# Bidirectional state-space layer with convolution and pooling branches and gated FFN

A Trainium2 kernel in Tile, and a series of changes to it. Each change is traced through the code, then its result is given.

The kernel sweeps four chunks of 512 tokens forward: it projects each with split F32R operands on the tensor engine, runs a forward state scan, and stores convolution and pooling branches into DRAM scratch such as `br` and `yac{c}`. It then walks the chunks backward with a second scan, an output mix and a gated feed-forward network whose down-projection ends the kernel. Python generators (`merge`, `side`), advanced by calls such as `tick`, interleave these stages, so the number of `next` calls decides the order in which the code writes its instructions. Dependencies on SBUF, PSUM and scratch tiles follow that written order. Slots are shared by tag, with several one-slot tags (`win`) and one-bank PSUM pools (`cc`, `lo`).

## The inputs

The reference program's inputs, by name, type and shape:

~~~text
x: float32 [1, 2048, 1024]
c: float32 [1, 1024]
ctx: float32 [1, 256, 1024]
c_ctx: float32 [1024]
w_mod: float32 [1, 1024, 6144]
b_mod: float32 [1, 6144]
w_in: float32 [1, 1024, 2320]
conv_dw_w: float32 [1, 31, 256]
conv_dw_b: float32 [1, 256]
conv_ln_g: float32 [1, 256]
conv_ln_b: float32 [1, 256]
conv_pw_w: float32 [1, 256, 256]
conv_pw_b: float32 [1, 256]
ssm_conv_w: float32 [1, 2, 4, 1024]
ssm_conv_b: float32 [1, 2, 1024]
ssm_dt_bias: float32 [1, 2, 8]
ssm_A_log: float32 [1, 2, 8]
ssm_D: float32 [1, 2, 8]
ssm_norm_g: float32 [1, 512]
pool_w: float32 [1, 4, 64, 64]
pool_scale: float32 [1, 256]
w_out: float32 [1, 1024, 1024]
ln1_g: float32 [1, 1024]
ln1_b: float32 [1, 1024]
w_up: float32 [1, 1024, 5632]
ffn_dw_w: float32 [1, 3, 3, 2816]
ffn_dw_b: float32 [1, 2816]
w_down: float32 [1, 2816, 1024]
ln2_g: float32 [1, 1024]
ln2_b: float32 [1, 1024]
~~~

## The kernel

This version passes the check below. Parts that the changes do not touch are left out, as marked.

~~~python
from contextlib import ExitStack
import concourse.bass as bass
import concourse.tile as tile
from concourse import mybir
from concourse.masks import make_identity
F32 = mybir.dt.float32
F32R = mybir.dt.float32r
AL = mybir.AluOpType
AF = mybir.ActivationFunctionType
PSUM = bass.MemoryType.PSUM
P = 128
SEQ = 2048
CTX = 256
D = 1024
KD = D // P
DSSM = 512
DFF = 2816
NF = DFF // P
CH = 512
NCH = SEQ // CH
NSUB = CH // P
HEADS = 8
TAPS = 31
ALPHA = 2.0 ** 0.25
LN_EPS = 1e-5
RMS_EPS = 1e-5
GW = 64
SB = 2
CUT = 704
YB = 3
LAG = TAPS // 2
COLS = [
# ... lines 33 to 36 left out
COFF = {}
# ... lines 38 to 41 left out
NCOL = _o
class Kern:
    def __init__(self, tc, t, scratch):
        self.tc, self.nc, self.t, self.s = tc, tc.nc, t, scratch
    def run(self):
        tc, t = self.tc, self.t
        with ExitStack() as es:
            self.cp = es.enter_context(tc.tile_pool(name="cp", bufs=1))
            self.wp = es.enter_context(tc.tile_pool(name="wp", bufs=2))
            self.lp = es.enter_context(tc.tile_pool(name="lp", bufs=2))
            ea, eb = ExitStack(), ExitStack()
            self.banks(ea, (("mm", 3), ("cc", 1), ("si", 1), ("so", 2), ("lo", 1)))
            self.consts()
            self.cbs = ExitStack()
            e1, e2, e3, e4, e5 = (ExitStack() for _ in range(5))
            self.sp = e1.enter_context(tc.tile_pool(name="sp", bufs=2, side="right"))
            self.ssd_consts()
            self.pc = e5.enter_context(tc.tile_pool(name="pc", bufs=2, side="right"))
            self.mod_first()
            self.p1 = e4.enter_context(tc.tile_pool(name="p1", bufs=2))
            e7 = ExitStack()
            self.ph = e7.enter_context(tc.tile_pool(name="ph", bufs=12))
            self.sd = [self.p1, self.p1]
            tail, side = self.sweep1()
            e5.close()
            e7.close()
            self.p2 = e2.enter_context(self.right("p2"))
            self.ngr = self.row(self.p2, t["norm_row"], "ngr")
            cat = [None] * 8
            with self.right("ss") as self.sd[1]:
                for _ in self.merge(tail, self.bwd(NCH - 1, cat, NSUB), side):
                    pass
            e4.close()
            ea.close()
            self.banks(eb, (("mm", 3), ("cv", 2), ("si", 1), ("so", 1), ("lo", 1)))
            self.p3 = e3.enter_context(tc.tile_pool(name="p3", bufs=2, reuse_waits="tile"))
            for _ in self.mix(NCH - 1, cat):
                pass
            self.ffn_pre()
            hs = self.ffn_h2(NCH - 1)
            for c in reversed(range(1, NCH)):
                side = self.back(c - 1)
                for f, _ in enumerate(self.ffn_up(c, hs)):
                    next(side, None)
                    if c == NCH - 1 or f % 2:
                        next(side, None)
                for _ in side:
                    pass
                hs = self.ffn_h2(c - 1)
            e2.close()
            e1.close()
            self.pd = es.enter_context(tc.tile_pool(name="pd", bufs=1, side="right", reuse_waits="tile"))
            wd = []
            for f, _ in enumerate(self.ffn_up(0, hs)):
                if f % 2:
                    wd.append(self.down_w(0, f // 2))
            e3.close()
            eb.close()
            self.dn = es.enter_context(tc.tile_pool(name="dn", bufs=8, space=PSUM, reuse_waits="tile"))
            self.p4 = es.enter_context(tc.tile_pool(name="p4", bufs=2, reuse_waits="tile"))
            self.ffn_rows()
            self.ffn_down(wd)
    def right(self, name):
        return self.tc.tile_pool(name=name, bufs=2, side="right", reuse_waits="tile")
    def merge(self, *gens):
        gens = list(gens)
        while gens:
            for g in list(gens):
                if next(g, gens) is gens:
                    gens.remove(g)
            yield
    def banks(self, es, what):
        for n, b in what:
            setattr(self, n, es.enter_context(self.tc.tile_pool(name=n, bufs=b, space=PSUM, reuse_waits="tile")))
    def bank(self, pool, name):
        return pool.tile([P, 512], F32, tag="b", name=name)
    def col(self, n, i):
        return self.cols[:, COFF[n] + i : COFF[n] + i + 1]
    def split(self, src, hi, lo):
        nc = self.nc
        nc.scalar.activation(hi, src, AF.Copy)
        nc.gpsimd.tensor_tensor(lo, src, hi.bitcast(F32), AL.subtract)
    def load_w(self, src, name):
        w = self.wp.tile([P, 1024], F32, tag="wraw", name=f"wr_{name}")
        hi = self.wp.tile([P, 1024], F32R, tag="whi", name=f"wh_{name}", bufs=3)
        lo = self.wp.tile([P, 1024], F32R, tag="wlo", name=f"wl_{name}", bufs=3)
        self.nc.sync.dma_start(w.rearrange("p (k t) -> p k t", k=2) if len(src.shape) == 3 else w, src)
        self.split(w, hi, lo)
        return hi, lo
    def mm3(self, out, a, b, first, last):
        nc = self.nc
        nc.tensor.matmul(out, a[0], b[0], start=first, stop=False)
        nc.tensor.matmul(out, a[0], b[1], start=False, stop=False)
        nc.tensor.matmul(out, a[1], b[0], start=False, stop=last)
    def rstd(self, out, var, pool, n, name, scale=1.0, eps=LN_EPS, np_=P):
        nc = self.nc
        v = pool.tile([P, n], F32, tag=f"rv{n}", name=f"rv_{name}")[:np_]
        nc.vector.tensor_scalar(v, var, scale, eps, AL.mult, AL.add)
        r = pool.tile([P, n], F32, tag=f"rr{n}", name=f"rr_{name}")[:np_]
        nc.gpsimd.tensor_tensor(r, v, self.mhalf[:np_, 0:1].to_broadcast([np_, n]), AL.pow)
        q = pool.tile([P, n], F32, tag=f"rq{n}", name=f"rq_{name}")[:np_]
        nc.vector.tensor_tensor(q, r, r, AL.mult)
        nc.vector.tensor_tensor(q, q, v, AL.mult)
        nc.vector.tensor_scalar(q, q, -0.5, 1.5, AL.mult, AL.add)
        nc.vector.tensor_tensor(out, r, q, AL.mult)
    def consts(self):
        nc, cp, t = self.nc, self.cp, self.t
        self.cols = cp.tile([P, NCOL], F32, name="cols")
        nc.sync.dma_start(self.cols, t["cols"])
        self.ident = cp.tile([P, P], F32, name="ident")
        make_identity(nc, self.ident)
        self.mhalf = cp.tile([P, 1], F32, name="mhalf")
        nc.gpsimd.memset(self.mhalf, -0.5)
        self.modc = cp.tile([P, 16, 2], F32, name="modc")
        self.modc2 = cp.tile([P, 32], F32, name="modc2")
        self.h2s = cp.tile([P, 8], F32, name="h2s")
        self.h2b = cp.tile([P, 8], F32, name="h2b")
        self.s = dict(self.s)
    def ssd_consts(self):
        nc, sp, t = self.nc, self.sp, self.t
        one = dict(bufs=1)
        self.tri = sp.tile([P, 2, P], F32, name="tri", **one)
        self.ones = sp.tile([P, P], F32, name="ones", **one)
# ... lines 165 to 168 left out
        self.drow = sp.tile([P, 2, 8], F32, name="drow", **one)
        nc.sync.dma_start(self.drow, t["d_rows"].unsqueeze(0).to_broadcast([P, 2, 8]))
        self.dtb = sp.tile([P, 16], F32, name="dtb", **one)
        nc.sync.dma_start(self.dtb, t["dt_rows"][0:1, :].to_broadcast([P, 16]))
        self.Arow = sp.tile([P, 16], F32, name="Arow", **one)
# ... lines 174 to 178 left out
    def mod_first(self):
        nc, tc, cp, t = self.nc, self.tc, self.cp, self.t
        self.scol = cp.tile([P, 8, 2], F32, name="scol")
# ... lines 182 to 184 left out
        with tc.tile_pool(name="pm", bufs=2) as pm:
            for q in range(2):
                js = slice(4 * q, 4 * q + 4)
                bank = self.bank(self.mm, f"mod{q}")
                acc = [pm.tile([P, 512], F32, tag=f"ma{m}", name=f"ma{q}_{m}", bufs=1) for m in range(2)]
                for k in range(KD):
                    w = pm.tile([P, 1024], F32, tag="wm", name=f"wm{q}_{k}", bufs=8)
                    nc.sync.dma_start(w, t["w_mod"][q, k])
                    nc.tensor.matmul(bank[0:2, :], self.scol[:, k, :], w[:, 512:1024], start=(k == 0), stop=(k == KD - 1))
                    for m in range(2):
                        sk = self.scol[:, k, m : m + 1]
                        if k == 0:
                            nc.vector.tensor_scalar(acc[m], w[:, 0:512], sk, 0.0, AL.mult, AL.add)
                        else:
                            nc.vector.scalar_tensor_tensor(acc[m], w[:, 0:512], sk, acc[m], AL.mult, AL.add)
                row = pm.tile([2, 512], F32, tag="mrow", name=f"mrow{q}")
                nc.scalar.activation(row, bank[0:2, :], AF.Copy)
                tp = self.bank(self.si, f"modT{q}")
                for j in range(4):
                    nc.tensor.transpose(tp[:, 2 * j : 2 * j + 2], row[:, j * P : (j + 1) * P], self.ident[0:2, 0:2])
                    for m in range(2):
                        o = 8 + 4 * j + 2 * m
                        nc.tensor.matmul(tp[:, o : o + 2], acc[m][:, j * P : (j + 1) * P], self.ones[:, 0:2], start=True, stop=True)
                bq = [bm[:, g, js].unsqueeze(2).to_broadcast([P, 4, 2]) for g in range(2)]
                nc.vector.tensor_tensor(mc[:, 0, js, :], tp[:, 8:24].rearrange("p (j m b) -> p j m b", m=2, b=2)[:, :, :, 0], bq[0], AL.add)
                nc.vector.scalar_tensor_tensor(mc[:, 1, js, :], tp[:, 0:8].rearrange("p (j m) -> p j m", m=2), 1.0, bq[1], AL.add, AL.add)
    def mod_half(self, q):
        nc, t, p1 = self.nc, self.t, self.p1
        acc = self.bank(self.lo, f"macp{q}")
        tot = self.p1.tile([P, 512], F32, tag="c31", name=f"macc{q}", bufs=3)
        for k in range(KD):
            w = self.p1.tile([P, 512], F32, tag="c31", name=f"wm2_{q}_{k}", bufs=3)
            nc.sync.dma_start(w, t["w_mod2"][q, k])
            sk = self.scol[:, k, 0:1]
            if k == 0:
                nc.vector.tensor_scalar(acc, w, sk, 0.0, AL.mult, AL.add)
            else:
                nc.vector.scalar_tensor_tensor(tot if k == KD - 1 else acc, w, sk, acc, AL.mult, AL.add)
        ps = self.bank(self.lo, f"modp{q}")
        for j in range(4):
            nc.tensor.matmul(ps[:, 2 * j : 2 * j + 2], tot[:, j * P : (j + 1) * P], self.ones[:, 0:2], start=True, stop=True)
        nc.vector.tensor_tensor(
            self.modc2[:, 4 * q : 4 * q + 4], ps[:, 0:8].rearrange("p (j m) -> p j m", m=2)[:, :, 0],
            self.cols[:, COFF["bmod"] + 16 + 4 * q : COFF["bmod"] + 20 + 4 * q], AL.add)
    def mod_finish(self):
        nc = self.nc
        s1 = self.modc2[:, 16:24]
        nc.vector.tensor_scalar(s1, s1, 1.0, 1.0, AL.mult, AL.add)
        g1 = self.cols[:, COFF["ln1_g"] : COFF["ln1_g"] + 8]
        b1 = self.cols[:, COFF["ln1_b"] : COFF["ln1_b"] + 8]
        nc.vector.tensor_tensor(self.h2s, s1, g1, AL.mult)
        nc.vector.tensor_tensor(self.h2b, s1, b1, AL.mult)
        nc.vector.tensor_tensor(self.h2b, self.h2b, self.modc2[:, 8:16], AL.add)
        self.g1a = self.cp.tile([P, 8], F32, name="g1a")
        nc.vector.tensor_scalar(self.g1a, self.modc2[:, 0:8], 1.0 / ALPHA, 0.0, AL.mult, AL.add)
        for r, o in ((1, 24),):
            tp = self.bank(self.mm, f"grT{r}")
            nc.tensor.transpose(tp[0:8, 0:P], self.modc2[:, o : o + 8], self.ident)
            gr = self.p1.tile([8, P], F32, tag="grow", name=f"grow{r}", bufs=1)
            nc.vector.tensor_copy(gr, tp[0:8, 0:P])
            nc.sync.dma_start(self.s[f"g{r + 1}"][0].rearrange("(a b) -> a b", b=P), gr)
    def make_h(self, src, n, m, name):
        nc, p1 = self.nc, self.p1
        hs = []
        for k in range(KD):
            x = self.pc.tile([P, 512], F32, tag="xr", name=f"x_{name}_{k}", bufs=3)
            nc.sync.dma_start(x[:, :n], src(k))
            hi = self.ph.tile([P, 512], F32R, tag="hhi", name=f"hhi_{name}_{k}", bufs=8)
            lo = self.ph.tile([P, 512], F32R, tag="hlo", name=f"hlo_{name}_{k}", bufs=8)
            nc.scalar.activation(x[:, :n], x[:, :n], AF.Identity, bias=self.modc[:, k, m : m + 1], scale=self.modc[:, 8 + k, m : m + 1])
            self.split(x[:, :n], hi[:, :n], lo[:, :n])
            hs.append((hi, lo))
        return hs
    def proj(self, w, hs, n, name, order=tuple(range(KD))):
        ps = self.bank(self.mm, f"ps_{name}")
        for k in order:
            a = [v[:, k * P : (k + 1) * P] for v in w]
            self.mm3(ps[:, :n], a, [v[:, :n] for v in hs[k]], k == order[0], k == order[-1])
        return ps
    def conv4(self, out, raw, lo, n, d, j, name):
        nc = self.nc
        acc = self.pc.tile([P, 515], F32, tag="cacc", name=f"ca_{name}", bufs=3)
        base = COFF["sc_w"] + (d * 8 + j) * 4
        for k in range(4):
            off = lo + (k if d == 0 else 3 - k)
            wk = self.cols[:, base + k : base + k + 1]
            if k == 0:
                nc.scalar.activation(acc[:, :n], raw[:, off : off + n], AF.Identity, bias=self.col("sc_b", d * 8 + j), scale=wk)
            else:
                nc.vector.scalar_tensor_tensor(acc[:, :n], raw[:, off : off + n], wk, acc[:, :n], AL.mult, AL.add)
        nc.scalar.activation(out, acc[:, :n], AF.Silu)
    def dt_path(self, hs, n, key, name):
        nc, sp = self.nc, self.sp
# ... lines 278 to 281 left out
        raw = self.p1.tile([40, 512], F32, tag="dtraw", name=f"dtr_{name}", bufs=1)
# ... lines 283 to 287 left out
        def tl(tag, cols=64, bufs=1):
            return (self.p1 if tag[2] == "_" else sp).tile([P, cols], F32, tag=tag, name=f"{tag}_{name}", bufs=bufs)
        x, e, q, s_, s2 = tl("dt_x"), tl("dt_e"), tl("dt_q"), tl("dt_s"), tl("dt_s2")
        V = nc.vector
# ... lines 292 to 312 left out
        def v4(v):
            return v.rearrange("p (d s h) -> p d s h", d=2, s=ns)
# ... lines 315 to 327 left out
        exf = sp.tile([P, 3, w], F32, tag=f"ex{key}", name=f"ex_{name}", bufs=1)
# ... lines 329 to 337 left out
        rows = self.p1.tile([32, 2, P], F32, tag="arows", name=f"ar_{name}", bufs=1)
        V.tensor_copy(rows[0:nh], cps[0:nh, 256:512].rearrange("p (d l) -> p d l", d=2))
        return rows
    def ssd_in(self, d, key, s, ui, off, want_y, name):
# ... lines 342 to 344 left out
        def hb(v):
            return v.unsqueeze(2).to_broadcast([P, 8, 64])
        def h3(v):
            return v.rearrange("p (h e) -> p h e", h=8)
        r = {}
        if want_y:
            E = self.sd[d].tile([P, 8, P], F32, tag="E", name=f"E_{name}", bufs=SB)
# ... lines 352 to 361 left out
        btm = self.sd[d].tile([P, 256], F32, tag="btm", name=f"btm_{name}", bufs=SB)
        nc.scalar.activation(btm, bps[:, 0:256], AF.Copy)
        if want_y:
            gtm = self.sd[d].tile([P, 2, P], F32, tag="gtm", name=f"gtm_{name}", bufs=2)
# ... lines 366 to 372 left out
        xde = self.sd[d].tile([P, 512], F32, tag="xde", name=f"xde_{name}", bufs=SB)
        nc.vector.tensor_tensor(h3(xde), h3(xps), hb(ex[:, 2, d, s, :]), AL.mult)
        if want_y:
            xdt = self.sd[d].tile([P, 512], F32, tag="xdt", name=f"xdt_{name}", bufs=SB)
            nc.vector.tensor_tensor(h3(xdt), h3(xps), hb(dt[:, d, s, :]), AL.mult)
            xD = self.sd[d].tile([P, 512], F32, tag="xD", name=f"xD_{name}", bufs=SB)
# ... lines 379 to 384 left out
    def ssd_out(self, d, key, s, r, name):
        nc, sp = self.nc, self.sp
        dt, cum, ex = self.acol[key]
        def hb(v):
            return v.unsqueeze(2).to_broadcast([P, 8, 64])
        def h3(v):
            return v.rearrange("p (h e) -> p h e", h=8)
# ... lines 392 to 395 left out
        new = (sp if d else self.p1).tile([P, 512], F32, tag=f"state{d}", name=f"state_{name}")
# ... lines 397 to 407 left out
        y = self.sd[d].tile([P, 512], F32, tag="y", name=f"y_{name}", bufs=NSUB if d else 2)
# ... lines 409 to 415 left out
    def ctx_part(self):
# ... lines 417 to 420 left out
        for j in range(6):
            ps = self.proj(self.load_w(t["w_x"][j], f"cx{j}"), hs, n, f"cx{j}")
            raw = self.pc.tile([P, 518], F32, tag="raw", name=f"raw_cx{j}", bufs=3)
# ... lines 424 to 426 left out
            f = self.p1.tile([P, 512], F32, tag="uf", name=f"uf_cx{j}", bufs=8)
            self.conv4(f[:, :n], raw, 0, n, 0, j, f"cxf{j}")
            self.conv4(f[:, n : 2 * n], raw, 3, n, 1, j, f"cxb{j}")
            uf.append(f)
        self.dt_path(hs, n, "x", "ctx")
        for i in range(2):
# ... lines 433 to 435 left out
    def sweep1(self):
        nc, t, p1 = self.nc, self.t, self.p1
        wd = self.pc.tile([P, 512], F32, tag="xr", name="wd_raw", bufs=3)[:, 0:320].rearrange("p (k c) -> p k c", k=8)
        nc.sync.dma_start(wd, t["w_dt"])
        hi = p1.tile([P, 8, 40], F32R, name="wd_hi", bufs=1)
        lo = p1.tile([P, 8, 40], F32R, name="wd_lo", bufs=1)
        self.split(wd, hi, lo)
        self.wdt = (hi, lo)
        self.pw = self.sp.tile([P, 2, 256], F32, name="pw", bufs=1)
        nc.sync.dma_start(self.pw, t["conv_pw_w"].rearrange("(k p) c -> p k c", p=P))
        self.plw = self.sp.tile([P, 2, P], F32, name="plw", bufs=1)
        nc.sync.dma_start(self.plw, t["pool_w"])
        self.pedge = self.sp.tile([P, 2, 16], F32, name="pedge", bufs=1)
        nc.sync.dma_start(self.pedge, t["pool_edge"])
        self.ctx_part()
        self.hal = None
        zero = p1.tile([P, LAG], F32, name="zero", bufs=1)
        nc.gpsimd.memset(zero, 0.0)
        for q in range(4):
            for o in (0, LAG + SEQ):
                nc.sync.dma_start(self.s["br"][q, :, o : o + LAG], zero)
        side = self.mods()
        for c in range(NCH):
            side = self.chunk(c, side)
        return side
    def mods(self):
        for q in range(8):
            self.mod_half(q)
            yield
        self.mod_finish()
    def scan_fwd(self, c, uf):
        ins = {}
        def fwd(s):
            ins[s] = self.ssd_in(0, c, s, uf, s * P, True, f"f{c}_{s}")
        def out(s):
            y = self.ssd_out(0, c, s, ins[s], f"f{c}_{s}")
            self.nc.sync.dma_start(self.s[f"yf{c}"][s * P : (s + 1) * P, :], y)
        fwd(0)
        yield
        for s in range(NSUB):
            if s + 1 < NSUB:
                fwd(s + 1)
                yield
            out(s)
            yield
    def chunk(self, c, side):
        nc, t, p1 = self.nc, self.t, self.p1
        n = CH
        last = c == NCH - 1
        def tick():
            next(side, None)
        hs = self.make_h(lambda k: t["xT"][k, :, c * CH : (c + 1) * CH], n, 0, f"c{c}")
        rows = self.dt_path(hs, n, c, f"c{c}")
        for d in range(2):
            nc.sync.dma_start(self.s[f"arow{c}"][d].rearrange("s h l -> (s h) l"), rows[:, d, :])
        tick()
        for _ in self.glu(c, hs):
            tick()
        conv = self.branches(c if last else c - 1, p1, self.cc) if c else None
        if c:
            side = self.merge(side, conv, conv)
        for _ in self.ppool(c, hs):
            tick()
        for _ in self.zproj(c, hs):
            tick()
        if c and not last:
            for _ in side:
                pass
        hal = None if last else p1.tile([P, 8, 3], F32, tag="hal", name=f"hal{c}")
        uf = [None] * 8
        for j in (4, 5, 6, 7, 0, 1, 2, 3):
            ps = self.proj(self.load_w(t["w_x"][j], f"x{c}_{j}"), hs, n, f"x{c}_{j}")
            raw = self.pc.tile([P, 518], F32, tag="raw", name=f"raw{c}_{j}", bufs=3)
            if c == 0:
                nc.gpsimd.memset(raw[:, 0:3], 0.0)
            else:
                nc.gpsimd.tensor_copy(raw[:, 0:3], self.hal[:, j, :])
            nc.scalar.activation(raw[:, 3:515], ps, AF.Copy)
            if last:
                nc.gpsimd.memset(raw[:, 515:518], 0.0)
            else:
                nc.gpsimd.tensor_copy(hal[:, j, :], raw[:, 512:515])
            f = self.p1.tile([P, 512], F32, tag="uf", name=f"uf{c}_{j}", bufs=8)
            self.conv4(f, raw, 0, n, 0, j, f"f{c}_{j}")
            uf[j] = f
            b = self.pc.tile([P, 515], F32, tag="ubc", name=f"ub{c}_{j}", bufs=2)
            i0 = 3 if c == 0 else 0
            m = 515 - i0 if last else 512 - i0
            self.conv4(b[:, :m], raw, i0, m, 1, j, f"b{c}_{j}")
            t0 = c * CH - 3 + i0
            nc.sync.dma_start(self.s["ub"][j, :, t0 : t0 + m], b[:, :m])
            if c == 0:
                tick()
        self.hal = hal
        if c == 0:
            for _ in side:
                pass
        scan = self.scan_fwd(c, uf)
        return (scan, conv) if last else scan
    def glu(self, c, hs):
        nc, t, p1, n = self.nc, self.t, self.p1, CH
        gl = p1.tile([P, 2, CH], F32, tag="gl", name=f"gl{c}")
        for j in range(2):
            pg = self.proj(self.load_w(t["w_x"][10 + j], f"g{c}_{j}"), hs, n, f"g{c}_{j}")
            sg = p1.tile([P, 512], F32, tag="z", name=f"sg{c}_{j}")
            yield
            nc.scalar.activation(sg, pg, AF.Tanh, scale=0.5)
            nc.vector.tensor_scalar(sg, sg, 0.5, 0.5, AL.mult, AL.add)
            pv = self.proj(self.load_w(t["w_x"][8 + j], f"a{c}_{j}"), hs, n, f"a{c}_{j}")
            nc.vector.tensor_tensor(gl[:, j, :], pv, sg, AL.mult)
            nc.sync.dma_start(self.s["br"][j, :, LAG + c * CH : LAG + (c + 1) * CH], gl[:, j, :])
            yield
    def ppool(self, c, hs):
        nc, t, p1, n = self.nc, self.t, self.p1, CH
        pb = p1.tile([P, 2, CH], F32, tag="gl", name=f"pb{c}")
        for j in range(2):
            pp = self.proj(self.load_w(t["w_x"][12 + j], f"p{c}_{j}"), hs, n, f"p{c}_{j}")
            nc.scalar.activation(pb[:, j, :], pp, AF.Copy)
            nc.sync.dma_start(self.s["br"][2 + j, :, LAG + c * CH : LAG + (c + 1) * CH], pb[:, j, :])
            yield
    def zproj(self, c, hs):
        nc, t, p1, n = self.nc, self.t, self.p1, CH
        zt = []
        for j in range(4):
            pz = self.proj(self.load_w(t["w_x"][14 + j], f"z{c}_{j}"), hs, n, f"z{c}_{j}")
            z = p1.tile([P, 512], F32, tag="zt", name=f"zt{c}_{j}", bufs=4)
            nc.scalar.activation(z, pz, AF.Copy)
            zt.append(z)
            yield
        for i in range(4):
            tp = self.bank(self.lo, f"zT{c}_{i}")
            for j in range(4):
                nc.tensor.transpose(tp[:, j * P : (j + 1) * P], zt[j][:, i * P : (i + 1) * P], self.ident)
            z = p1.tile([P, 512], F32, tag="z", name=f"zs{c}_{i}", bufs=2)
            nc.scalar.activation(z, tp, AF.Silu)
            nc.sync.dma_start(self.s[f"zs{c}"][i * P : (i + 1) * P, :], z)
            yield
    def branches(self, c, cb, bank):
        nc = self.nc
        t0 = c * CH
        def win(q):
            b = cb.tile([P, 2, CH + 2 * LAG], F32, tag="win", name=f"win{c}_{q}", bufs=1)
            nc.sync.dma_start(b, self.s["br"][2 * q : 2 * q + 2, :, t0 : t0 + CH + 2 * LAG].rearrange("j p t -> p j t"))
            return b
        yield from self.conv_branch(c, cb, win(0), bank)
        b = win(1)
        for j in range(2):
            self.pool_branch(c, cb, b, j)
            yield
    def keep(self, cb, ps, c, q, **kw):
        y = cb.tile([P, 512], F32, tag="cvt", name=f"ya{c}_{q}")
        self.nc.scalar.activation(y, ps, **kw)
        self.nc.sync.dma_start(self.s[f"yac{c}"][q], y)
    def conv_branch(self, c, cb, gl, bank):
        nc = self.nc
        accs = []
        for j in range(2):
            w = [self.col("dw_w", j * TAPS + k) for k in range(TAPS)]
            out = cb.tile([P, CH], F32, tag="c31", name=f"c31_{c}_{j}", bufs=3)
            acc = self.bank(bank, f"c31p_{c}_{j}") if bank else out
            nc.scalar.activation(acc, gl[:, j, 0:CH], AF.Identity, bias=self.col("dw_b", j), scale=w[0])
            for k in range(1, TAPS):
                nc.vector.scalar_tensor_tensor(out if k == TAPS - 1 else acc, gl[:, j, k : k + CH], w[k], acc, AL.mult, AL.add)
                if k % 6 == 0:
                    yield
            accs.append(out)
        mv = self.lp.tile([P, 4, 2], F32, tag="cmv", name=f"cmv{c}")
        cv = []
        for q in (0, 2):
            tp = self.bank(self.lo, f"ct{c}_{q}")
# ... lines 606 to 609 left out
            v = cb.tile([P, 512], F32, tag="cvt", name=f"ctv{c}_{q}")
            nc.scalar.activation(v, tp, AF.Copy)
            for s in range(2):
                x = v[:, s * 256 : (s + 1) * 256]
                cv.append(x)
                st = self.lp.tile([P, 6], F32, tag="cst", name=f"cst{c}_{q}_{s}")
                nc.vector.bn_stats(st, x)
                nc.vector.bn_aggr(mv[:, q + s, :], st)
        rs = self.lp.tile([P, 4], F32, tag="crs", name=f"crs{c}")
        self.rstd(rs, mv[:, :, 1], self.lp, 4, f"c{c}")
        for s in range(4):
            nc.vector.tensor_scalar(cv[s], cv[s], mv[:, s, 0:1], rs[:, s : s + 1], AL.subtract, AL.mult)
        yield
        for j in range(2):
            bt = self.bank(self.lo, f"cb{c}_{j}")
            for s in range(4):
                nc.tensor.transpose(bt[:, s * P : (s + 1) * P], cv[s][:, j * P : (j + 1) * P], self.ident)
            nc.scalar.activation(accs[j], bt, AF.Silu, bias=self.col("ln_b", j), scale=self.col("ln_g", j))
        yield
        for m in range(2):
            ps = self.bank(self.lo, f"pw{c}_{m}")
            for k in range(2):
                nc.tensor.matmul(ps, self.pw[:, k, m * P : (m + 1) * P], accs[k], start=(k == 0), stop=(k == 1))
            self.keep(cb, ps, c, m, func=AF.Identity, bias=self.col("pw_b", m), scale=1.0)
        yield
    def pool_branch(self, c, cb, pb, j):
        nc = self.nc
        G = nc.gpsimd
        n = CH
        b = pb[:, j, :]
        s2 = cb.tile([P, 544], F32, tag="ps2", name=f"ps2_{c}_{j}", bufs=1)
        s4 = cb.tile([P, 544], F32, tag="ps4", name=f"ps4_{c}_{j}", bufs=1)
        def dbl(dst, src, i0, m, sh, p0=0):
            G.tensor_tensor(dst[p0:, i0 : i0 + m], src[p0:, i0 : i0 + m], src[p0:, i0 + sh : i0 + sh + m], AL.add)
# ... lines 644 to 653 left out
        r = cb.tile([P, CH], F32, tag="c31", name=f"pr{c}_{j}", bufs=3)
        for p0, sm, off in parts:
            pr = slice(p0, p0 + 64)
            if c == 0:
                nc.vector.tensor_tensor(sm[pr, off : off + 8], sm[pr, off : off + 8], self.pedge[pr, j, 0:8], AL.mult)
            if c == NCH - 1:
                e = off + n - 8
                nc.vector.tensor_tensor(sm[pr, e : e + 8], sm[pr, e : e + 8], self.pedge[pr, j, 8:16], AL.mult)
            nc.vector.scalar_tensor_tensor(r[pr, :], sm[pr, off : off + n], self.cols[pr, COFF["p_inv"] + j : COFF["p_inv"] + j + 1], b[pr, LAG : LAG + n], AL.mult, AL.subtract)
        ps = self.bank(self.lo, f"pl{c}_{j}")
        nc.tensor.matmul(ps, self.plw[:, j, :], r, start=True, stop=True)
        self.keep(cb, ps, c, 2 + j, func=AF.Copy, scale=self.col("p_scale", j))
    def row(self, pool, src, name):
        n = src.shape[-1]
        r = pool.tile([P, n], F32, name=name, bufs=1)
        self.nc.sync.dma_start(r, src.to_broadcast([P, n]))
        return r
    def back(self, c):
        cat = [None] * 8
        if c == NCH - 2:
            self.cb = self.cbs.enter_context(self.right("cb"))
            side = self.branches(c, self.cb, None)
        else:
            side = iter(())
        with self.right("ss") as self.sd[1]:
            yield from self.merge(self.bwd(c, cat, 0), side, side)
        self.cbs.close()
        yield from self.mix(c, cat)
    def yac(self, c, cat):
        nc = self.nc
        for j in (0, 1, 6, 7):
            yr = self.mx.tile([P, 512], F32, tag="yac", name=f"yac{c}_{j}")
            nc.sync.dma_start(yr, self.s[f"yac{c}"][j if j < 2 else j - 4])
            hi = self.mx.tile([P, 512], F32R, tag="yah", name=f"yah{c}_{j}", bufs=4)
            lo = self.mx.tile([P, 512], F32R, tag="yal", name=f"yal{c}_{j}", bufs=4)
            self.split(yr, hi, lo)
            cat[j] = (hi, lo)
    def bwd(self, c, cat, lag):
        nc, p2 = self.nc, self.p2
        ybh = p2.tile([P, 4, 512], F32R, tag="ybh", name=f"ybh{c}", bufs=1)
        ybl = p2.tile([P, 4, 512], F32R, tag="ybl", name=f"ybl{c}", bufs=1)
        for i in range(4):
            cat[2 + i] = (ybh[:, i, :], ybl[:, i, :])
        ins = {}
        def first(s):
            t0 = c * CH + s * P
            u = self.sd[1].tile([P, 8, P], F32, tag="ur", name=f"ubr{c}_{s}")
            nc.scalar.dma_start(u, self.s["ub"][:, :, t0 : t0 + P].rearrange("j p t -> p j t"))
            ins[s] = self.ssd_in(1, c, s, [u[:, j, :] for j in range(8)], 0, True, f"b{c}_{s}")
        def scan(s):
            ins[s] = self.ssd_out(1, c, s, ins[s], f"b{c}_{s}")
        def rest(s):
            nm = f"{c}_{s}"
            rs_ = slice(s * P, (s + 1) * P)
            yf = p2.tile([P, 512], F32, tag="yf", name=f"yfr{nm}", bufs=YB)
            nc.sync.dma_start(yf, self.s[f"yf{c}"][rs_, :])
            zs = p2.tile([P, 512], F32, tag="yf", name=f"zsr{nm}", bufs=YB)
            nc.sync.dma_start(zs, self.s[f"zs{c}"][rs_, :])
            nc.vector.tensor_tensor(yf, yf, ins[s], AL.add)
            nc.vector.tensor_tensor(yf, yf, zs, AL.mult)
            sq = p2.tile([P, 1], F32, tag="sq", name=f"sq{nm}")
            nc.scalar.activation(zs, yf, AF.Square, accum_out=sq)
            rs = p2.tile([P, 1], F32, tag="yrs", name=f"yrs{nm}")
            self.rstd(rs, sq, p2, 1, f"y{nm}", scale=1.0 / DSSM, eps=RMS_EPS)
            nc.vector.scalar_tensor_tensor(yf, yf, rs, self.ngr, AL.mult, AL.mult)
            tp = self.bank(self.lo, f"yt{nm}")
            for i in range(4):
                nc.tensor.transpose(tp[:, i * P : (i + 1) * P], yf[:, i * P : (i + 1) * P], self.ident)
            tp3 = tp.rearrange("p (i l) -> p i l", i=4)
            ts = slice(s * P, (s + 1) * P)
            nc.scalar.activation(ybh[:, :, ts], tp3, AF.Copy)
            nc.vector.tensor_tensor(ybl[:, :, ts], tp3, ybh[:, :, ts].bitcast(F32), AL.subtract)
        order = list(reversed(range(NSUB)))
        first(order[0])
        yield
        for n, s in enumerate(order):
            if n + 1 < NSUB:
                first(order[n + 1])
                yield
            scan(s)
            if not lag:
                rest(s)
            yield
        for s in order if lag else ():
            rest(s)
            yield
    def mix(self, c, cat):
        with self.right("mx") as self.mx:
            self.yac(c, cat)
            if c < NCH - 1:
                yield
                yield
            yield from self.mix_rows(c, cat)
    def mix_rows(self, c, cat):
        nc, t = self.nc, self.t
        cs = slice(c * CH, (c + 1) * CH)
        xs = self.mx.tile([P, 4, 1024], F32, tag="xt", name=f"xt{c}", bufs=1)
        def turn(f):
            tp = self.bank(self.lo, f"rT{c}_{f}")
            for i in range(4):
                nc.tensor.transpose(tp[:, i * P : (i + 1) * P], rt[f][:, i * P : (i + 1) * P], self.ident)
            nc.scalar.activation(xs[:, :, f * P : (f + 1) * P], tp.rearrange("p (i l) -> p i l", i=4), AF.Copy)
        rt = []
        for f in range(8):
            x = self.mx.tile([P, 512], F32, tag="rt", name=f"rt{c}_{f}", bufs=2)
            nc.sync.dma_start(x, t["xT"][f, :, cs])
            ps = self.proj(self.load_w(t["w_o"][f], f"o{c}_{f}"), cat, CH, f"o{c}_{f}", (0, 1, 6, 7, 2, 3, 4, 5))
            nc.vector.scalar_tensor_tensor(x, ps, self.g1a[:, f : f + 1], x, AL.mult, AL.add)
            rt.append(x)
            if f:
                turn(f - 1)
            yield
        turn(7)
        for i in range(4):
# ... lines 768 to 770 left out
            nc.sync.dma_start(self.s[f"x1n{c}"][i * P : (i + 1) * P, :], x)
        yield
        for f in range(8):
            tp = self.bank(self.lo, f"ht{c}_{f}")
            for i in range(4):
                nc.tensor.transpose(tp[:, i * P : (i + 1) * P], xs[:, i, f * P : (f + 1) * P], self.ident)
            h = self.lp.tile([P, 512], F32, tag="ctv", name=f"h2_{c}_{f}")
            nc.scalar.activation(h, tp, AF.Identity, bias=self.h2b[:, f : f + 1], scale=self.h2s[:, f : f + 1])
            nc.sync.dma_start(self.s[f"h2T{c}"][f], h)
            if f % 4 == 3:
                yield
    def ln_stat(self, x, pool, name, eps=LN_EPS):
        nc = self.nc
        st = pool.tile([P, 2, 6], F32, tag="lst", bufs=4, name=f"st_{name}")
        for h in range(2):
            nc.vector.bn_stats(st[:, h, :], x[:, h * 512 : (h + 1) * 512])
        mv = pool.tile([P, 2], F32, tag="lmv", bufs=4, name=f"mv_{name}")
        nc.vector.bn_aggr(mv, st)
        rs = pool.tile([P, 1], F32, tag="lrs", bufs=4, name=f"rs_{name}")
        self.rstd(rs, mv[:, 1:2], pool, 1, name, eps=eps)
        return mv, rs
    def ffn_pre(self):
        nc, p3 = self.nc, self.p3
        self.gbuf = []
        for i in range(3):
            g = p3.tile([P, 12, 66], F32, name=f"gbuf{i}", bufs=1)
            nc.gpsimd.memset(g, 0.0)
            self.gbuf.append(g)
        self.gi = 0
    def ffn_rows(self):
        nc, t, p4 = self.nc, self.t, self.p4
        self.g2r = self.row(p4, self.s["g2"], "g2r")
        self.agr = self.row(p4, t["ln_rows"][0:1, :], "agr")
        self.abr = self.row(p4, t["ln_rows"][1:2, :], "abr")
        for r in (self.agr, self.abr):
            nc.gpsimd.tensor_scalar(r, r, ALPHA, 0.0, AL.mult, AL.add)
        self.l2g = self.row(p4, t["ln_rows"][2:3, :], "l2g")
        self.l2b = self.row(p4, t["ln_rows"][3:4, :], "l2b")
    def ffn_h2(self, c):
        nc, p3 = self.nc, self.p3
        n = CH if c == NCH - 1 else CH + P
        hs = []
        for k in range(KD):
            h = p3.tile([P, CH + P], F32, tag="h2r", name=f"h2r{c}_{k}")
            nc.sync.dma_start(h[:, 0:CH], self.s[f"h2T{c}"][k])
            if n > CH:
                nc.sync.dma_start(h[:, CH:n], self.s[f"h2T{c + 1}"][k, :, 0:P])
            hi = p3.tile([P, CH + P], F32R, tag="h2h", name=f"h2h{c}_{k}", bufs=11)
            lo = p3.tile([P, CH + P], F32R, tag="h2l", name=f"h2l{c}_{k}", bufs=11)
            self.split(h[:, :n], hi[:, :n], lo[:, :n])
            hs.append((hi, lo))
        return hs
    def ffn_up(self, c, hs):
        nc, t, p3 = self.nc, self.t, self.p3
        n = CH if c == NCH - 1 else CH + P
        v0 = P if c else 0
        spans = [(v0, n - v0)] if c else [(0, n // 2), (n // 2, n // 2)]
        for f in range(NF):
            G = self.gbuf[self.gi % 3]
            self.gi += 1
            if c < NCH - 1:
                car = p3.tile([P, 3, GW], F32, tag="car", name=f"car{c}_{f}", bufs=3)
                nc.sync.dma_start(car, self.s[f"gc{c + 1}"][f])
            w = self.load_w(t["w_up"][f, 0], f"ug{c}_{f}")
            ps = self.bank(self.mm, f"ug{c}_{f}")
            for k in range(KD):
                self.mm3(ps, [v[:, k * P : (k + 1) * P] for v in w], [v[:, 0:CH] for v in hs[k]], k == 0, k == KD - 1)
            nc.scalar.activation(G[:, 1:9, 1:65], ps.rearrange("p (r w) -> p r w", w=GW), AF.Copy)
            if c < NCH - 1:
                nc.gpsimd.tensor_copy(G[:, 9:12, 1:65], car)
            if c:
                nc.sync.dma_start(self.s[f"gc{c}"][f], G[:, 1:4, 1:65])
            accf = p3.tile([P, CH + P], F32, tag="fg", name=f"fg{c}_{f}")
            wc = [self.col("f_w", f * 9 + i) for i in range(9)]
            for o, m in spans:
                r0, nr = 1 + o // GW, m // GW
                acc = self.bank(self.cv, f"fa{c}_{f}_{o}")[:, :m].rearrange("p (r w) -> p r w", w=GW)
                nc.scalar.activation(acc, G[:, r0 : r0 + nr, 1:65], AF.Identity, bias=self.col("f_b", f), scale=wc[4])
                for i in range(9):
                    if i != 4:
                        dr, dc = r0 - 1 + i // 3, i % 3
                        nc.vector.scalar_tensor_tensor(acc, G[:, dr : dr + nr, dc : dc + GW], wc[i], acc, AL.mult, AL.add)
                nc.scalar.activation(accf[:, o - v0 : o - v0 + m], acc.rearrange("p r w -> p (r w)"), AF.Gelu_apprx_tanh)
            w = self.load_w(t["w_up"][f, 1], f"uv{c}_{f}")
            g = p3.tile([P, CH + P], F32, tag="g", name=f"g{c}_{f}", bufs=3)
            for o, m in spans:
                ps = self.bank(self.mm, f"uv{c}_{f}_{o}")[:, :m]
                for k in range(KD):
                    self.mm3(ps, [v[:, k * P : (k + 1) * P] for v in w], [v[:, o : o + m] for v in hs[k]], k == 0, k == KD - 1)
                nc.vector.tensor_tensor(g[:, o - v0 : o - v0 + m], ps, accf[:, o - v0 : o - v0 + m], AL.mult)
            nc.sync.dma_start(self.s[f"gs{c}"][f, :, v0:CH], g[:, 0 : CH - v0])
            if n > CH:
                nc.sync.dma_start(self.s[f"gs{c + 1}"][f, :, 0:P], g[:, CH - v0 : n - v0])
            yield
    def down_w(self, hf, kp):
        nc = self.nc
        w = self.wp.tile([P, 1024], F32, tag="wraw", name=f"wr_d{hf}_{kp}")
        hi = self.pd.tile([P, 1024], F32R, tag="dh", name=f"dh{hf}_{kp}", bufs=NF // 2)
        lo = self.pd.tile([P, 1024], F32R, tag="dl", name=f"dl{hf}_{kp}", bufs=NF // 2)
        nc.sync.dma_start(w, self.t["w_dn"][hf, kp])
        self.split(w, hi, lo)
        return hi, lo
    def ffn_down(self, wd):
        nc, p4 = self.nc, self.p4
        part = {}
        for hf in range(2):
            hsl = slice(hf * 512, (hf + 1) * 512)
            for c in reversed(range(NCH)):
# ... lines 879 to 902 left out
                for i in range(4):
                    if hf == 0:
                        m = part[c, i] = p4.tile([P, 512], F32, tag="part", name=f"fm{c}_{i}", bufs=16)
                        nc.vector.tensor_tensor(m, acc[i], self.g2r[:, hsl], AL.mult)
                    else:
                        r = rs[i]
                        nc.vector.tensor_tensor(r[:, 0:512], r[:, 0:512], part[c, i], AL.add)
                        m = p4.tile([P, 512], F32, tag="fm", name=f"fn{c}_{i}")
# ... lines 911 to 916 left out
    def res_row(self, c, i):
        nc = self.nc
        r = self.p4.tile([P, 1024], F32, tag="r1", name=f"r1_{c}_{i}", bufs=4)
        nc.sync.dma_start(r, self.s[f"x1n{c}"][i * P : (i + 1) * P, :])
        nc.vector.tensor_tensor(r, r, self.agr, AL.mult)
        nc.vector.tensor_tensor(r, r, self.abr, AL.add)
        return r
    def finish_row(self, c, i, r):
# ... lines 925 to 930 left out
        else:
            nb = self.lp.tile([P, 1], F32, tag="lnb", name=f"nb{c}_{i}")
# ... lines 933 to 938 left out
SCRATCH = {
# ... lines 940 to 948 left out
    def a(n):
        return np.asarray(inp[n], dtype=np.float32) if np.asarray(inp[n]).dtype != np.float32 else np.asarray(inp[n])
    def colt(v):
        return v.reshape(-1, P).T
    def mt(w):
        return w.reshape(KD, P, -1, P).transpose(2, 1, 0, 3)
    def pairs(w):
        k = w.shape[0] // P
        return w.reshape(k // 2, 2, P, w.shape[1]).transpose(0, 2, 1, 3)
# ... lines 958 to 1017 left out
def build(arrays, debug=()):
    import concourse.bacc as bacc
    nc = bacc.Bacc("TRN2", target_bir_lowering=False, num_devices=1, dynamic_dma_scratch_size=1024)
    t = {k: nc.dram_tensor(f"in_{k}", v.shape, F32, kind="ExternalInput").ap() for k, v in arrays.items()}
    t["out"] = nc.dram_tensor("out_0", (SEQ, D), F32, kind="ExternalOutput").ap()
    with tile.TileContext(nc, schedule_with_timeline_sim=True) as tc:
        with tc.tile_pool(name="scr", bufs=1, space=bass.MemoryType.DRAM) as dp:
            s = {}
            for k, shape in SCRATCH.items():
                if k in debug:
                    s[k] = nc.dram_tensor(f"dbg_{k}", shape, F32, kind="ExternalOutput").ap()
                else:
                    s[k] = dp.tile(list(shape), F32, name=f"scr_{k}")
            Kern(tc, t, s).run()
    return nc
def kernel(**inputs):
    from concourse.bass_utils import run_bass_kernel_spmd
    arrays = layout(inputs)
    nc = build(arrays)
    r = run_bass_kernel_spmd(nc, [{f"in_{k}": v for k, v in arrays.items()}], core_ids=[0])
    return r.results[0]["out_0"].reshape(1, SEQ, D)
~~~

## The check

Each version is built for the chip and then run in the instruction-level simulator with its race detector on. The run must end, and the outputs must be finite and agree with the reference within bounds. A version can fail by a data race (a PSUM bank conflict among them), a semaphore race, a deadlock, NaN or inf, wrong values, a read of memory that it has not written, or a refusal by the build. The simulator fills memory that was never written with NaN and refuses most reads of bytes that still belong to an earlier tile. Tile gives a tile its slot at its first write; tiles of one tag take their slots in the order in which the code first writes them, while other ready work may be reordered; a deadlock over slots is found when the kernel is built.

## Change 1, to the kernel above

~~~diff
--- before.py
+++ after.py
@@ -491,8 +491,8 @@
         tick()
         for _ in self.glu(c, hs):
             tick()
-        conv = self.branches(c if last else c - 1, p1, self.cc) if c else None
-        if c:
+        conv = self.branches(c, p1, self.cc) if last else None
+        if last:
             side = self.merge(side, conv, conv)
         for _ in self.ppool(c, hs):
             tick()
~~~

The change makes `chunk` create and merge a `branches` generator only in the last chunk, where earlier chunks after the first also ran one for chunk `c - 1`. Two things are to be checked: whether every `yac{c}` buffer is written before `yac` reads it, and whether `side` in the middle chunks still carries all of `scan_fwd` to its end before the `uf` slots are rewritten.

`keep` stores into `self.s[f"yac{c}"][q]` with the `c` that its `branches` call was given. In `chunk` that call is now `self.branches(c, p1, self.cc) if last else None`, made with c = 3. In `back` it stands under `if c == NCH - 2`, made with c = 2. Chunks 1 and 2 take `None`, so the stores for c = 0 and c = 1 are gone, while `yac` still loads its four slabs for c = 3, 2, 1 and 0.

`side` in chunks 1 and 2 is the previous chunk's `scan_fwd`, which ends on its ninth `next`. One tick, four from `glu`, two from `ppool` and eight from `zproj` make fifteen, and `for _ in side: pass` precedes the loop that rewrites `uf`. This place holds.

`yac3` is stored by the end of the merge in `run`, and `yac2` in `back(2)` ahead of its `mix`. `back(1)` then loads `yac1`, scratch with no store ahead of the load, so every element it reads is NaN.

Verdict: it produces NaN or inf.

Result: the version produced NaN or inf.

~~~text
NonfiniteError: scr_yac1_71 has 65536 nan elements, 100%
~~~

## Change 2, to the kernel above

~~~diff
--- before.py
+++ after.py
@@ -79,12 +79,17 @@
                 pass
             self.ffn_pre()
             hs = self.ffn_h2(NCH - 1)
+            cb = e2.enter_context(self.right("cb"))
+            convs = [self.branches(c, cb, None) for c in reversed(range(NCH - 1))]
             for c in reversed(range(1, NCH)):
                 side = self.back(c - 1)
                 for f, _ in enumerate(self.ffn_up(c, hs)):
                     next(side, None)
                     if c == NCH - 1 or f % 2:
                         next(side, None)
+                    for _ in range(2 if len(convs) == NCH - 1 else 1):
+                        if convs and next(convs[0], self) is self:
+                            convs.pop(0)
                 for _ in side:
                     pass
                 hs = self.ffn_h2(c - 1)
@@ -210,7 +215,7 @@
                 nc.vector.scalar_tensor_tensor(mc[:, 1, js, :], tp[:, 0:8].rearrange("p (j m) -> p j m", m=2), 1.0, bq[1], AL.add, AL.add)
     def mod_half(self, q):
         nc, t, p1 = self.nc, self.t, self.p1
-        acc = self.bank(self.lo, f"macp{q}")
+        acc = self.bank(self.cc, f"macp{q}")
         tot = self.p1.tile([P, 512], F32, tag="c31", name=f"macc{q}", bufs=3)
         for k in range(KD):
             w = self.p1.tile([P, 512], F32, tag="c31", name=f"wm2_{q}_{k}", bufs=3)
@@ -220,6 +225,9 @@
                 nc.vector.tensor_scalar(acc, w, sk, 0.0, AL.mult, AL.add)
             else:
                 nc.vector.scalar_tensor_tensor(tot if k == KD - 1 else acc, w, sk, acc, AL.mult, AL.add)
+        return tot
+    def mod_sum(self, q, tot):
+        nc = self.nc
         ps = self.bank(self.lo, f"modp{q}")
         for j in range(4):
             nc.tensor.matmul(ps[:, 2 * j : 2 * j + 2], tot[:, j * P : (j + 1) * P], self.ones[:, 0:2], start=True, stop=True)
@@ -459,9 +467,15 @@
             side = self.chunk(c, side)
         return side
     def mods(self):
+        late = None
         for q in range(8):
-            self.mod_half(q)
-            yield
+            acc = self.mod_half(q)
+            yield
+            if late:
+                self.mod_sum(*late)
+            late = (q, acc)
+        yield
+        self.mod_sum(*late)
         self.mod_finish()
     def scan_fwd(self, c, uf):
         ins = {}
@@ -491,8 +505,8 @@
         tick()
         for _ in self.glu(c, hs):
             tick()
-        conv = self.branches(c if last else c - 1, p1, self.cc) if c else None
-        if c:
+        conv = self.branches(c, p1, self.cc) if last else None
+        if last:
             side = self.merge(side, conv, conv)
         for _ in self.ppool(c, hs):
             tick()
@@ -524,8 +538,7 @@
             self.conv4(b[:, :m], raw, i0, m, 1, j, f"b{c}_{j}")
             t0 = c * CH - 3 + i0
             nc.sync.dma_start(self.s["ub"][j, :, t0 : t0 + m], b[:, :m])
-            if c == 0:
-                tick()
+            tick()
         self.hal = hal
         if c == 0:
             for _ in side:
@@ -596,9 +609,11 @@
             nc.scalar.activation(acc, gl[:, j, 0:CH], AF.Identity, bias=self.col("dw_b", j), scale=w[0])
             for k in range(1, TAPS):
                 nc.vector.scalar_tensor_tensor(out if k == TAPS - 1 else acc, gl[:, j, k : k + CH], w[k], acc, AL.mult, AL.add)
-                if k % 6 == 0:
+                if k % 4 == 0:
                     yield
             accs.append(out)
+            yield
+        yield
         mv = self.lp.tile([P, 4, 2], F32, tag="cmv", name=f"cmv{c}")
         cv = []
         for q in (0, 2):
@@ -619,6 +634,7 @@
         self.rstd(rs, mv[:, :, 1], self.lp, 4, f"c{c}")
         for s in range(4):
             nc.vector.tensor_scalar(cv[s], cv[s], mv[:, s, 0:1], rs[:, s : s + 1], AL.subtract, AL.mult)
+        yield
         yield
         for j in range(2):
             bt = self.bank(self.lo, f"cb{c}_{j}")
@@ -670,14 +686,8 @@
         return r
     def back(self, c):
         cat = [None] * 8
-        if c == NCH - 2:
-            self.cb = self.cbs.enter_context(self.right("cb"))
-            side = self.branches(c, self.cb, None)
-        else:
-            side = iter(())
         with self.right("ss") as self.sd[1]:
-            yield from self.merge(self.bwd(c, cat, 0), side, side)
-        self.cbs.close()
+            yield from self.bwd(c, cat, 0)
         yield from self.mix(c, cat)
     def yac(self, c, cat):
         nc = self.nc
~~~

The change moves `branches` for all chunks but the last into the `ffn_up` loop, and splits `mod_half` so that a delayed `mod_sum` reads `tot`. Two things are to be checked: whether the three `c31` slots suffice while `tot` waits for `mod_sum`, and whether `branches` has written each `yac{c}` before `back` reaches the `yac` that reads it.

`mods` calls `mod_half(q)`, yields, and then runs `mod_sum` for q - 1, so the `tot` of q - 1 lives through `mod_half(q)`. `tot` takes its slot at k = 7, its first write. Until then two `c31` slots serve the `w` tiles in turn; at k = 7 the three slots hold the older `tot`, the last `w` and the new `tot`. `mod_sum` for q - 1 is written before the next `w`, so three suffice.

For c = 3 each f advances `side` twice and only afterwards `convs[0]`, twice while three generators remain. `bwd(2, cat, 0)` yields eight times, so the ninth `next` on `side`, at f = 4, enters `mix` and runs `yac(2, cat)`.

`convs[0]`, the generator of chunk 2, has then had eight steps, from f = 0 to 3. Its first accumulator alone uses seven yields at `k % 4 == 0` and one after `accs.append(out)`, so no `keep` has been reached. The loads of `yac2` are written ahead of every store to it and read NaN.

Verdict: it produces NaN or inf.

Result: the version produced NaN or inf.

~~~text
NonfiniteError: scr_yac2_79 has 65536 nan elements, 100%
~~~

## Change 3, to the kernel above

~~~diff
--- before.py
+++ after.py
@@ -531,7 +531,12 @@
             for _ in side:
                 pass
         scan = self.scan_fwd(c, uf)
-        return (scan, conv) if last else scan
+        if last:
+            return scan, conv
+        if c == NCH - 2:
+            return scan
+        conv = self.branches(c, p1, self.cc)
+        return self.merge(scan, conv, conv)
     def glu(self, c, hs):
         nc, t, p1, n = self.nc, self.t, self.p1, CH
         gl = p1.tile([P, 2, CH], F32, tag="gl", name=f"gl{c}")
~~~

The change makes `chunk` return, for the first two chunks, `scan_fwd` merged with a `branches` generator of the same chunk, while the existing `branches` call stays. Two things are to be checked: whether every `br` column that `win` loads is written before that load, and whether two `branches` generators of one chunk can share the single `win` slot and the `cc` bank.

In chunk 1 the first `tick()` stands before `for _ in self.glu(c, hs)`. Its `side` comes from chunk 0, so this tick runs `win(0)` of the new generator for chunk 0, call it A, over `br` columns 0 to 541. `glu` stores columns 527 to 541 only later. That load is faulty, but it shows only in execution, and the second place stops the build first.

Five ticks give A ten steps, which finish its taps. The in-chunk call then starts B, also for chunk 0. On the first `ppool` tick B's `win(0)` takes the one `win` slot and its first `acc` the one `cc` bank. On the next tick A's fourteenth step asks for `win(1)`.

The `win` slot returns after B's second accumulator, which waits for the `cc` bank. That bank returns at B's tap 30, which first writes B's `c31` output. The code writes A's `r`, also `c31`, before that output, and `r` reads A's `win(1)`. The circle is closed.

Verdict: it deadlocks.

Result: the version deadlocked.

~~~text
DeadlockException: Deadlock detected!
Tile c31p_0_1_2744 (needed by I-2745, InstActivation from kernel.py::601) is waiting for a slot of tag 'b' of pool 'cc' (bufs=1); all of that tag's slots are held by c31p_0_0_2555.
Tile win0_1_2637 (needed by I-2638, InstDMACopy from kernel.py::583) is waiting for a slot of tag 'win' of pool 'p1' (bufs=1); all of that tag's slots are held by win0_0_2552.
Tile raw2_7_4631 (needed by I-4632, InstTensorCopy from kernel.py::512) is waiting for a slot of tag 'raw' of pool 'pc' (bufs=3); all of that tag's slots are held by raw2_4_4481, raw2_5_4531, raw2_6_4581.
[cut]
~~~

## Change 4, to the kernel above

~~~diff
--- before.py
+++ after.py
@@ -491,8 +491,8 @@
         tick()
         for _ in self.glu(c, hs):
             tick()
-        conv = self.branches(c if last else c - 1, p1, self.cc) if c else None
-        if c:
+        conv = self.branches(c, p1, self.cc) if last else None
+        if last:
             side = self.merge(side, conv, conv)
         for _ in self.ppool(c, hs):
             tick()
@@ -531,7 +531,12 @@
             for _ in side:
                 pass
         scan = self.scan_fwd(c, uf)
-        return (scan, conv) if last else scan
+        if last:
+            return scan, conv
+        if c == NCH - 2:
+            return scan
+        conv = self.branches(c, p1, self.cc)
+        return self.merge(scan, conv, conv)
     def glu(self, c, hs):
         nc, t, p1, n = self.nc, self.t, self.p1, CH
         gl = p1.tile([P, 2, CH], F32, tag="gl", name=f"gl{c}")
~~~

The change starts `branches` for each of the first two chunks alongside that chunk's returned `scan_fwd`, and keeps the in-chunk call only for the last chunk. Two things are to be checked: whether each `yac{c}` buffer still has a writer ahead of its read in `yac`, and whether `glu` and `ppool` have written all `br` columns in a window before `win` loads it.

Chunks 0 and 1 return `self.merge(scan, conv, conv)` with `branches` for their own `c`, and chunks 1 and 2 exhaust it at `for _ in side: pass`, so `yac0` and `yac1` are stored in the sweep. `yac2` comes from the merge in `back(2)`, and `yac3` from the last chunk, whose ten ticks after `glu` give its generator more than the sixteen calls it needs. Each stands ahead of the `mix` that calls `yac`, so every buffer has its writer.

`win` loads columns `t0 : t0 + CH + 2 * LAG`, which is 0 to 541 for chunk 0. `sweep1` stores zeros in 0 to 14 and `glu` of chunk 0 stores 15 to 526; 527 to 541 are the first fifteen tokens of chunk 1. `win(1)` is the fourteenth step, on the seventh tick, after both `ppool` stores of chunk 1.

`win(0)` is the first step, and chunk 1's first `tick()` stands before its `glu`. The load is therefore written ahead of the stores: 15 columns × 128 partitions × 2 slabs, 3840 elements, are NaN.

Verdict: it produces NaN or inf.

Result: the version produced NaN or inf.

~~~text
NonfiniteError: scr_br_60 has 3840 nan elements, 2.7675276752767526%
~~~

## Change 5, to the kernel above

~~~diff
--- before.py
+++ after.py
@@ -79,12 +79,17 @@
                 pass
             self.ffn_pre()
             hs = self.ffn_h2(NCH - 1)
+            cb = e2.enter_context(self.right("cb"))
+            convs = [self.branches(c, cb, None) for c in reversed(range(NCH - 1))]
             for c in reversed(range(1, NCH)):
-                side = self.back(c - 1)
+                side, at = self.back(c - 1), None
                 for f, _ in enumerate(self.ffn_up(c, hs)):
-                    next(side, None)
-                    if c == NCH - 1 or f % 2:
-                        next(side, None)
+                    for _ in range(2 if len(convs) == NCH - 1 else 1):
+                        if convs and next(convs[0], self) is self:
+                            convs.pop(0)
+                    for _ in range(2 if c == NCH - 1 or f % 2 else 1):
+                        if at != "mix" or len(convs) < c:
+                            at = next(side, None)
                 for _ in side:
                     pass
                 hs = self.ffn_h2(c - 1)
@@ -210,8 +215,8 @@
                 nc.vector.scalar_tensor_tensor(mc[:, 1, js, :], tp[:, 0:8].rearrange("p (j m) -> p j m", m=2), 1.0, bq[1], AL.add, AL.add)
     def mod_half(self, q):
         nc, t, p1 = self.nc, self.t, self.p1
-        acc = self.bank(self.lo, f"macp{q}")
-        tot = self.p1.tile([P, 512], F32, tag="c31", name=f"macc{q}", bufs=3)
+        acc = self.bank(self.cc, f"macp{q}")
+        tot = self.p1.tile([P, 512], F32, tag="cvt", name=f"macc{q}")
         for k in range(KD):
             w = self.p1.tile([P, 512], F32, tag="c31", name=f"wm2_{q}_{k}", bufs=3)
             nc.sync.dma_start(w, t["w_mod2"][q, k])
@@ -220,6 +225,9 @@
                 nc.vector.tensor_scalar(acc, w, sk, 0.0, AL.mult, AL.add)
             else:
                 nc.vector.scalar_tensor_tensor(tot if k == KD - 1 else acc, w, sk, acc, AL.mult, AL.add)
+        return tot
+    def mod_sum(self, q, tot):
+        nc = self.nc
         ps = self.bank(self.lo, f"modp{q}")
         for j in range(4):
             nc.tensor.matmul(ps[:, 2 * j : 2 * j + 2], tot[:, j * P : (j + 1) * P], self.ones[:, 0:2], start=True, stop=True)
@@ -459,9 +467,15 @@
             side = self.chunk(c, side)
         return side
     def mods(self):
+        late = None
         for q in range(8):
-            self.mod_half(q)
-            yield
+            acc = self.mod_half(q)
+            yield
+            if late:
+                self.mod_sum(*late)
+            late = (q, acc)
+        yield
+        self.mod_sum(*late)
         self.mod_finish()
     def scan_fwd(self, c, uf):
         ins = {}
@@ -491,8 +505,8 @@
         tick()
         for _ in self.glu(c, hs):
             tick()
-        conv = self.branches(c if last else c - 1, p1, self.cc) if c else None
-        if c:
+        conv = self.branches(c, p1, self.cc) if last else None
+        if last:
             side = self.merge(side, conv, conv)
         for _ in self.ppool(c, hs):
             tick()
@@ -596,9 +610,11 @@
             nc.scalar.activation(acc, gl[:, j, 0:CH], AF.Identity, bias=self.col("dw_b", j), scale=w[0])
             for k in range(1, TAPS):
                 nc.vector.scalar_tensor_tensor(out if k == TAPS - 1 else acc, gl[:, j, k : k + CH], w[k], acc, AL.mult, AL.add)
-                if k % 6 == 0:
+                if k % 4 == 0:
                     yield
             accs.append(out)
+            yield
+        yield
         mv = self.lp.tile([P, 4, 2], F32, tag="cmv", name=f"cmv{c}")
         cv = []
         for q in (0, 2):
@@ -619,6 +635,7 @@
         self.rstd(rs, mv[:, :, 1], self.lp, 4, f"c{c}")
         for s in range(4):
             nc.vector.tensor_scalar(cv[s], cv[s], mv[:, s, 0:1], rs[:, s : s + 1], AL.subtract, AL.mult)
+        yield
         yield
         for j in range(2):
             bt = self.bank(self.lo, f"cb{c}_{j}")
@@ -670,14 +687,9 @@
         return r
     def back(self, c):
         cat = [None] * 8
-        if c == NCH - 2:
-            self.cb = self.cbs.enter_context(self.right("cb"))
-            side = self.branches(c, self.cb, None)
-        else:
-            side = iter(())
         with self.right("ss") as self.sd[1]:
-            yield from self.merge(self.bwd(c, cat, 0), side, side)
-        self.cbs.close()
+            yield from self.bwd(c, cat, 0)
+        yield "mix"
         yield from self.mix(c, cat)
     def yac(self, c, cat):
         nc = self.nc
~~~

The change runs `branches` inside the `ffn_up` loop with a "mix" marker holding back `mix`, and splits `mod_half` from a delayed `mod_sum`, with `tot` under `cvt`. Two things are to be checked: whether each `yac{c}` is fully written before `mix` reads it, including in the final `for _ in side`, and whether the two `cvt` slots and the `cc` bank serve the delayed `mod_sum`.

Each f steps `convs[0]` before `side`, twice while three generators remain and once afterwards. The printed yields of a generator are 16 over the two accumulators, then 1, 2, 1 and 1, and 2 for pooling: 23, so the 24th call pops it. Chunk 2's is popped at f = 11 of c = 3. Chunk 1's gets ten steps there and is popped at f = 13 of c = 2; chunk 0's gets eight there and is popped at f = 15 of c = 1.

`back` yields "mix" ahead of `mix`, and `side` passes it only when `len(convs) < c`, after that pop. All pops fall before f = 21, so the final `for _ in side` also follows the stores. `yac3` is completed by the merge before `mix(NCH - 1, cat)`.

`mod_half(q)` writes its `tot` while that of q - 1 waits, and `mod_sum` for q - 1 precedes `mod_half(q + 1)`: two `cvt` tiles, two slots. `acc` is last read at k = 7, which frees the one `cc` bank; `mod_sum` uses `lo`. The closing `self.mod_sum(*late)` covers q = 7 before `mod_finish`.

Verdict: it passes the check.

Result: the version passed the check.

## Change 6, on top of change 5

~~~diff
--- before.py
+++ after.py
@@ -87,9 +87,6 @@
                     for _ in range(2 if len(convs) == NCH - 1 else 1):
                         if convs and next(convs[0], self) is self:
                             convs.pop(0)
-                    for _ in range(2 if c == NCH - 1 or f % 2 else 1):
-                        if at != "mix" or len(convs) < c:
-                            at = next(side, None)
                 for _ in side:
                     pass
                 hs = self.ffn_h2(c - 1)
@@ -216,7 +213,7 @@
     def mod_half(self, q):
         nc, t, p1 = self.nc, self.t, self.p1
         acc = self.bank(self.cc, f"macp{q}")
-        tot = self.p1.tile([P, 512], F32, tag="cvt", name=f"macc{q}")
+        tot = self.p1.tile([P, 512], F32, tag="c31", name=f"macc{q}", bufs=3)
         for k in range(KD):
             w = self.p1.tile([P, 512], F32, tag="c31", name=f"wm2_{q}_{k}", bufs=3)
             nc.sync.dma_start(w, t["w_mod2"][q, k])
@@ -538,8 +535,7 @@
             self.conv4(b[:, :m], raw, i0, m, 1, j, f"b{c}_{j}")
             t0 = c * CH - 3 + i0
             nc.sync.dma_start(self.s["ub"][j, :, t0 : t0 + m], b[:, :m])
-            if c == 0:
-                tick()
+            tick()
         self.hal = hal
         if c == 0:
             for _ in side:
@@ -689,7 +685,6 @@
         cat = [None] * 8
         with self.right("ss") as self.sd[1]:
             yield from self.bwd(c, cat, 0)
-        yield "mix"
         yield from self.mix(c, cat)
     def yac(self, c, cat):
         nc = self.nc
~~~

The change stops advancing `side` inside the `ffn_up` loop, drops the "mix" marker, moves `tot` to the `c31` tag and ticks after every `j`. Two things are to be checked: whether the three `c31` slots suffice while `tot` waits for `mod_sum`, and whether `branches` has written `yac{c}` by the time `for _ in side` runs `back` after the loop.

`mod_half` draws `w` and `tot` from three `c31` slots, and `tot` takes one at its first write, k = 7. The `tot` of q - 1 is then still live, since `mod_sum` for it follows the yield. The slots hold that `tot`, the last `w` and the new `tot`: three. During k = 0 to 6 two slots serve the `w` tiles, each free after its one vector operation. `mod_sum` for q - 1 is written before the first `w` of q + 1, so its slot returns without waiting for later work. Chunk 0 has no `branches` to compete for the tag, and it drains `mods`.

A generator in `convs` has 23 printed yields, so its 24th call pops it. Two calls per f finish chunk 2's at f = 11 of c = 3. One per f finishes chunk 1's at f = 13 of c = 2 and chunk 0's at f = 15 of c = 1.

`back(c - 1)` now runs wholly in `for _ in side`, after f = 21. Every `keep` for `yac{c - 1}` therefore stands ahead of the loads in `yac`.

Verdict: it passes the check.

Result: the version passed the check.

## Change 7, on top of change 5

~~~diff
--- before.py
+++ after.py
@@ -538,8 +538,7 @@
             self.conv4(b[:, :m], raw, i0, m, 1, j, f"b{c}_{j}")
             t0 = c * CH - 3 + i0
             nc.sync.dma_start(self.s["ub"][j, :, t0 : t0 + m], b[:, :m])
-            if c == 0:
-                tick()
+            tick()
         self.hal = hal
         if c == 0:
             for _ in side:
@@ -610,11 +609,9 @@
             nc.scalar.activation(acc, gl[:, j, 0:CH], AF.Identity, bias=self.col("dw_b", j), scale=w[0])
             for k in range(1, TAPS):
                 nc.vector.scalar_tensor_tensor(out if k == TAPS - 1 else acc, gl[:, j, k : k + CH], w[k], acc, AL.mult, AL.add)
-                if k % 4 == 0:
+                if k % 6 == 0:
                     yield
             accs.append(out)
-            yield
-        yield
         mv = self.lp.tile([P, 4, 2], F32, tag="cmv", name=f"cmv{c}")
         cv = []
         for q in (0, 2):
~~~

The change ticks after every `j` in all chunks, and makes `conv_branch` yield every six taps without the extra yields after each accumulation. Two things are to be checked: whether `branches` writes each `yac{c}` before `mix` reads it under the new step count, and whether the last chunk's `branches`, with ticks now also in the `j` loop, can obtain and release its `c31`, `cvt`, `cc` and `lo` slots.

`conv_branch` now yields at taps 6, 12, 18, 24 and 30 of each accumulator, ten in all, then two, one and one; pooling adds two. That is 16 yields, and the 17th call pops a generator. For c = 3, two calls per f pop chunk 2's at f = 8. Chunk 1's has 14 steps by f = 21 and is popped at f = 2 of c = 2; chunk 0's is popped at f = 19 there. `side` passes "mix" only when `len(convs) < c`, so each `yac{c}` is stored ahead of its loads.

In the last chunk the merged `conv` gets two steps on each of ten ticks, two from `ppool` and eight from `zproj`. Its 17 calls end on the ninth, so the new ticks after each `j` find `side` finished.

On the way, two `out` tiles fit three `c31` slots and are read by the `pw` matmuls before `r` is written. Two `v` tiles fill `cvt` and are transposed before any `keep`. Tap 30 frees `cc`, and each `lo` bank is filled and read within one step.

Verdict: it passes the check.

Result: the version passed the check.
